# A change to a kernel

A Trainium2 kernel in Tile. Each change is traced through the code before it is run; then its result is given, and at the end why.

## The inputs

From the reference program:

~~~python
D_MODEL = 1024
BATCH = 1
SEQ = 512
DEPTH = 2
GRID_W = 64
CTX_LEN = 256
N_MIXERS = 2
N_ATTN_LAYERS = (DEPTH + 1) // 2
N_SSD_LAYERS = DEPTH // 2
EPS = 1e-6
HEAD_DIM = 64
N_HEADS = D_MODEL // HEAD_DIM
N_KV_HEADS = N_HEADS // 4
GQA_GROUP = N_HEADS // N_KV_HEADS
Q_DIM = N_HEADS * HEAD_DIM
KV_DIM = N_KV_HEADS * HEAD_DIM
QKV_DIM = Q_DIM + 2 * KV_DIM
Q_BLOCK = 128
ROPE_THETA = 10000.0
ROPE_AXIS_DIM = HEAD_DIM // 2
D_INNER = 2 * D_MODEL
SSM_HEAD_DIM = 64
N_SSM_HEADS = D_INNER // SSM_HEAD_DIM
N_SSM_GROUPS = 8
HEADS_PER_GROUP = N_SSM_HEADS // N_SSM_GROUPS
D_STATE = 128
D_CONV = 5
CHUNK = 128
GN = N_SSM_GROUPS * D_STATE
CONV_DIM = D_INNER + 2 * GN
SSD_IN_DIM = D_INNER + CONV_DIM + 2 * N_SSM_HEADS
D_FF = 2816
FFN_CONV = 3
kernel_name = "hybrid_gqa_ssd_prefix_dit_block"
~~~

The reference program's inputs, by name, type and shape:

~~~text
x: float32 [1, 512, 1024]
c: float32 [1, 1024]
ctx: float32 [1, 256, 1024]
c_ctx: float32 [1024]
ada_w: float32 [2, 1024, 6144]
ada_b: float32 [2, 6144]
norm_mix_w: float32 [2, 1024]
norm_ffn_w: float32 [2, 1024]
attn_w_qkv: float32 [1, 1024, 1536]
attn_q_norm: float32 [1, 64]
attn_k_norm: float32 [1, 64]
attn_w_o: float32 [1, 1024, 1024]
ssd_w_in: float32 [1, 1024, 6208]
ssd_conv_w: float32 [1, 5, 4096]
ssd_conv_b: float32 [1, 4096]
ssd_dt_bias_f: float32 [1, 8, 4]
ssd_dt_bias_b: float32 [1, 8, 4]
ssd_a_log_f: float32 [1, 8, 4]
ssd_a_log_b: float32 [1, 8, 4]
ssd_d: float32 [1, 8, 4]
ssd_norm_w: float32 [1, 2048]
ssd_w_out: float32 [1, 2048, 1024]
ffn_w_up: float32 [2, 1024, 5632]
ffn_conv_w: float32 [2, 3, 2816]
ffn_conv_b: float32 [2, 2816]
ffn_w_down: float32 [2, 2816, 1024]
~~~

## The kernel

This version passes the check below. Parts that the changes do not touch are left out, as marked.

~~~python
from contextlib import ExitStack
import numpy as np
import concourse.bass as bass
from concourse import mybir
P = 128
F32 = mybir.dt.float32
F32R = mybir.dt.float32r
AF = mybir.ActivationFunctionType
ALU = mybir.AluOpType
AX = mybir.AxisListType
PSUM = bass.MemoryType.PSUM
D = 1024
KT = D // P
L = 512
C = 256
T = L + C
HD = 64
NH = 16
NKV = 4
FF = 2816
NFT = FF // P
EPS = 1e-6
PC = {}
_n = 0
def _col(name, n):
    global _n
    PC[name] = _n
    _n += n
# ... lines 29 to 45 left out
NPAR = _n
CST_IDENT, CST_BLK, CST_SEL, CST_COS, CST_SIN = 0, 128, 130, 132, 132 + L
NCST = 132 + 2 * L
class Ctx:
    pass
def t3(g, name, dt=F32, n=T):
    return g.t3p.tile([P, n], dt, tag="t3", bufs=g.n3, name=name)
def t4(g, name, dt=F32):
    return g.p.tile([P, 1024], dt, tag="t4", bufs=10, name=name)
def _r(ap):
    return ap.bitcast(F32)
def split(g, src, hi, lo, lo_engine="dve", pin=False):
    nc = g.nc
    keep = g.tc.keep_in_program_order if pin else lambda i: i
    keep(nc.scalar.copy(hi, src))
    eng = nc.vector if lo_engine == "dve" else nc.gpsimd
    keep(eng.tensor_tensor(lo, src, _r(hi), ALU.subtract))
def load_w(g, dram, lo_engine="dve", pin=False):
    st = t4(g, "wst")
    wh = t4(g, "wh", F32R)
    wl = t4(g, "wl", F32R)
    g.nc.sync.dma_start(st, dram)
    split(g, st, wh, wl, lo_engine=lo_engine, pin=pin)
    return wh, wl
def mm3(g, w, outs, first, last):
    wh, wl = w
    mm = g.nc.tensor.matmul
    for out, (ah, al) in outs:
        mm(out, wh, ah, start=first, stop=False)
        mm(out, wh, al, start=False, stop=False)
    for out, (ah, al) in outs:
        mm(out, wl, ah, start=False, stop=last)
def ada(g, src, layer, chunks, m0, nm, big=True):
# ... lines 79 to 81 left out
    st = []
# ... lines 83 to 89 left out
    ps = Bank(g, "ps_ada")
# ... lines 91 to 95 left out
    tr = g.t3p.tile([P, 512], F32, tag="t2", bufs=6, name="ada_tr")[:, 0:n]
# ... lines 97 to 102 left out
def modulation(g, ps, layer, ch, m0, nm, nv=2):
    nc = g.nc
    c0 = PC[f"adab{layer}"] + ch * KT + m0
    md = g.mod[layer][ch][:, m0 : m0 + nm, :nv]
    nc.vector.tensor_tensor(md, ps, g.par[:, c0 : c0 + nm].unsqueeze(2).broadcast_to([P, nm, nv]), ALU.add)
    if ch in (1, 4):
        n0 = PC[("nmix" if ch == 1 else "nffn") + str(layer)] + m0
        nc.vector.scalar_tensor_tensor(g.moda[layer][ch][:, m0 : m0 + nm, :nv], md, 1.0,
                                       g.par[:, n0 : n0 + nm].unsqueeze(2).broadcast_to([P, nm, nv]),
                                       ALU.add, ALU.mult)
def ada_dve(g):
    nc = g.nc
    cb = g.t3p.tile([P, 2 * D], F32, name="cb")
    nc.sync.dma_start(cb, g.I["cflat"].broadcast_to([P, 2 * D]))
    follow(g, nc.scalar.activation(cb, cb, AF.Silu))
    for layer, ch, nv in [(0, 5, 2)] + [(1, ch, 2 if ch < 2 else 1) for ch in range(6)]:
        md = g.mod[layer][ch]
        for m in range(KT):
            w = g.t3p.tile([P, D], F32, tag="wada", bufs=3, name="wada")
            nc.sync.dma_start(w, g.I["adaT"][(ch + 1 if layer else 0) * KT + m])
            for v in range(nv):
                junk = g.t3p.tile([P, D], F32, tag="junk", bufs=1, name="junk")
# ... lines 125 to 128 left out
BREAK = object()
class Fill:
    def __init__(self):
        self.q, self.cool, self.left = [], {}, 0.0
    def add(self, gen):
        self.q.append(gen)
    def run(self, us):
        self.left = min(self.left, 0.0) + us
        self.cool = {g: n - 1 for g, n in self.cool.items() if n > 1}
        for g in list(self.q):
            while self.left > 0 and g not in self.cool:
                r = next(g, None)
                if r is None:
                    self.q.remove(g)
                    break
                if r is BREAK:
                    self.cool[g] = 3
                    self.left -= 1.0
                else:
                    self.left -= r
    def require(self, gen):
        for _ in gen:
            pass
        if gen in self.q:
            self.q.remove(gen)
    def drain(self):
        for g in self.q:
            for _ in g:
                pass
        self.q = []
def follow(g, bi):
    if g.last_act is not None:
        g.tc.add_manual_dep(bi.ins, g.last_act.ins.name, mybir.DependencyInfo(
            mybir.DependencyClass.NoSync, mybir.DependencyReason.DATA), reason="order of tables")
    g.last_act = bi
def ln_exp(g):
    follow(g, g.nc.scalar.preload_act_table_set("natural_log_exp_and_others"))
def rstd_rows(g, sq, n, cols, width, name, bank):
# ... lines 167 to 169 left out
    ps = bank(f"ss{name}")
    for t in range(nt):
        nc.tensor.matmul(ps[:, t * c : (t + 1) * c], sq[:, t * P : (t + 1) * P], cols, start=True, stop=True)
    small = lambda nm: g.p.tile([P, nt * c], F32, tag="rst", bufs=8, name=nm)
# ... lines 174 to 178 left out
    nc.vector.scalar_tensor_tensor(u, y, -0.5, u, ALU.mult, ALU.mult)
    rb = t3(g, f"rb{name}", n=n)
    wide = lambda v: v.unsqueeze(2).broadcast_to([P, nt * c, P // c])
    nc.vector.scalar_tensor_tensor(rb.rearrange("p (a b) -> p a b", b=P // c), wide(u), 1.5, wide(y), ALU.add, ALU.mult)
    yield BREAK
    out = []
    for t0 in range(0, nt, 4):
# ... lines 186 to 189 left out
def parts(x, a=0, b=1 << 30):
    x = x if isinstance(x, list) else [x]
    out, c = [], 0
    for ap in x:
        n = ap.shape[-1]
        lo, hi = max(a, c), min(b, c + n)
        if lo < hi:
            out.append((ap[:, lo - c : hi - c], lo - a, hi - a))
        c += n
    return out
def htiles(g, n, name):
    return tuple(g.p.tile([P, n], F32R, tag=f"h{n}", bufs=16, name=f"{p}{name}") for p in ("hh", "hl"))
def modulated(g, hl, x, rs, a, b, layer, ca, cb, v, m, pool=False):
    nc = g.nc
    n = b - a
    t = t3(g, "ht", n=n)
    for ap, c0, c1 in parts(x[m], a, b):
        nc.vector.scalar_tensor_tensor(t[:, c0:c1], ap, g.moda[layer][ca][:, m, v : v + 1], rs[:, c0:c1],
                                       ALU.mult, ALU.mult)
    bias = g.mod[layer][cb][:, m, v : v + 1]
    hi, lo = (h[:, a:b] for h in hl)
    if pool:
        nc.scalar.activation(t, t, AF.Identity, bias=bias)
        nc.scalar.copy(hi, t)
        nc.gpsimd.tensor_tensor(lo, t, _r(hi), ALU.subtract)
        return
    nc.scalar.activation(hi, t, AF.Identity, bias=bias)
    nc.vector.scalar_tensor_tensor(lo, t, bias, _r(hi), ALU.add, ALU.subtract)
SEGS = {1: [(1, 0, C)], 0: [(0, 0, L // 2), (0, L // 2, L)]}
def ending(streams):
    return [s for i in reversed(range(len(streams))) for s in SEGS[i]]
def S(g, name):
    return g.ps.tile([P, 1024], F32, tag="S", bufs=2, name=name)
def Bank(g, name):
    return g.ps.tile([P, 512], F32, tag="B", bufs=4, name=name)
class Norm:
    def __init__(self, g, layer, ca, cb, streams, name):
        self.g, self.a, self.name, self.streams = g, (layer, ca, cb), name, streams
        self.h = [[htiles(g, n, f"{name}{i}_{m}") for m in range(KT)] for i, (n, v) in enumerate(streams)]
        self.acc = {}
    def sq(self, seg, x, m):
        i, a, b = seg
        nc = self.g.nc
        sq = t3(self.g, f"sq{self.name}", n=b - a)
        for ap, c0, c1 in parts(x[i][m], a, b):
            nc.scalar.activation(sq[:, c0:c1], ap, AF.Square)
        if m in (0, 6):
            self.acc[seg, m] = sq
            return
        acc = self.acc[seg, 6 if m == 7 else 0]
        (nc.vector if m == 7 else nc.gpsimd).tensor_tensor(acc, acc, sq, ALU.add)
        if m == 7:
            nc.vector.tensor_tensor(acc, acc, self.acc[seg, 0], ALU.add)
    def gen(self, seg, x, lag=2):
        i, a, b = seg
        g, nc, n = self.g, self.g.nc, b - a
        for _ in range(lag):
# ... lines 247 to 249 left out
        for _ in range(lag):
            yield
        rs = t3(g, f"rs{self.name}", n=n)
        nc.scalar.copy(rs, next(rows)[0][:, :n])
        for m in range(KT):
            modulated(g, self.h[i][m], x[i], rs, a, b, *self.a, self.streams[i][1], m,
                      pool=m in ((1, 4) if a else (1, 3, 5, 7)))
            yield
def gemm_in(g, tiles, h, off, segs):
    for run in segs:
        for ps, w in tiles:
            for k in range(KT):
                ks = slice(k * P, (k + 1) * P)
                mm3(g, (w[0][:, ks], w[1][:, ks]),
                    [(ps[:, off[i] + a : off[i] + b], tuple(t[:, a:b] for t in h[i][k])) for i, a, b in run],
                    k == 0, k == KT - 1)
                yield
def firsts(g, *units):
    return [load_w(g, u) for u in units]
def first_tiles(g, ws, norm, bg):
    ends = ending(norm.streams)
    tiles = [(S(g, "ps_first"), w) for w in ws]
    for _ in gemm_in(g, tiles, norm.h, (0, L), [[s] for s in ends]):
        next(bg, None)
    for _ in bg:
        pass
    return [ps for ps, _ in tiles]
def attention(g, fill, X, late):
    nc, I = g.nc, g.I
    S64 = slice(0, 64), slice(64, 128)
    Bk, Sb = (lambda name: Bank(g, name)), (lambda name: S(g, name))
    t2 = lambda name, dt=F32: g.t3p.tile([P, 512], dt, tag="t2", bufs=6, name=name)
    g.h = [[htiles(g, n, f"a{i}_{m}") for m in range(KT)] for i, n in enumerate((L, C))]
    hl, hc = g.h
    kn = g.par[:, PC["kn"] : PC["kn"] + 1]
    ET = mybir.EngineType
# ... lines 286 to 291 left out
    def slab_tile(name):
        if not spare:
            return t3(g, name, F32R)
        tag, bufs, n = spare.pop(0)
        return g.t3p.tile([P, n], F32R, tag=tag, bufs=bufs, name=name)[:, :W6]
    def slab():
        k = len(slabs)
        slabs.append(None)
        st = t4(g, "wst")[:, :W6]
        nc.sync.dma_start(st, I["wslab"][k])
        yield
        slabs[k] = hi, lo = slab_tile("wsh"), slab_tile("wsl")
        split(g, st, hi, lo, lo_engine="pool" if k < 7 else "dve")
    loads = [slab() for _ in range(KT)]
    xs = [[X[:, m, c0:c1] for m in range(KT)] for c0, c1 in ((0, L), (L, T))]
    next(mods[0])
    next(loads[0])
    nc.sync.dma_start(g.cst, I["cst"][:, :CST_COS])
    for m in range(1, 5):
        next(mods[m])
        next(loads[m])
        if m == 2:
            for a in range(0, KT, 4):
                nc.sync.dma_start(X[:, a : a + 4, L:], I["ctxT"][a * P : (a + 4) * P].rearrange("(k p) t -> p k t", p=P))
    warm = Bk("warm")
    def warmth(n):
        for _ in range(n):
            nc.tensor.matmul(warm[:, :P], g.ones, g.ones, start=True, stop=True)
    warmth(38)
    acc = t3(g, "acc", n=L)
    for m in range(KT):
        sq = t2("sql") if m else acc
        nc.scalar.activation(sq, xs[0][m], AF.Square)
        if m:
            nc.vector.tensor_tensor(acc, acc, sq, ALU.add)
    norm = rstd_rows(g, acc, L, g.ones[:, :1], D, "a", Bk)
    g.qn8 = g.const.tile([P, 1], F32, name="qn8")
    nc.vector.tensor_scalar(g.qn8, g.par[:, PC["qn"] : PC["qn"] + 1], HD ** -0.5, None, ALU.mult)
    e = g.p.tile([P, 2 * KT], F32, name="silu")
# ... lines 331 to 338 left out
    rsl, _, _ = next(norm)
    next(mods[0])
    next(loads[0], None)
    modulated(g, hl[0], xs[0], rsl, 0, L, 0, 1, 0, 0, 0)
    rs_ps, rsl = rsl, t3(g, "rsl", n=L)
    nc.scalar.copy(rsl, rs_ps)
    pl = [Sb("ps_l") for _ in range(2)]
    pl = [pl[j // 2][:, (j % 2) * 512 : (j % 2) * 512 + 512] for j in range(4)] + [Bk("ps_l"), Bk("ps_l")]
    def k_step(m, j, out, h):
        ks = slice(j * P, (j + 1) * P)
        mm3(g, tuple(w[:, ks] for w in slabs[m]), [(out, h[m])], m == 0, m == KT - 1)
    for m in range(KT):
        if 1 <= m < KT - 5 + 1:
            next(mods[m + 5 - 1])
            next(loads[m + 5 - 1])
        if m == 1:
            sqc = t3(g, "sqc", n=C)
        if m in (1, 2):
            for a in range(4 * m - 4, 4 * m):
# ... lines 358 to 361 left out
        if m == 3:
            norm = rstd_rows(g, sqc, C, g.ones[:, :1], D, "a", Bk)
            next(norm)
        if m == 4:
            rsc = t3(g, "rsc", n=C)
            pt, _, _ = next(norm)
            nc.scalar.copy(rsc, pt[:, :C])
        for j in range(6):
            if m + 1 < KT and j == 0:
                next(mods[m + 1])
            k_step(m, j, pl[j], hl)
            if m + 1 < KT:
                if j == 0:
                    next(loads[m + 1], None)
                if j == 0 + 1:
                    next(mods[m + 1])
                    modulated(g, hl[m + 1], xs[0], rsl, 0, L, 0, 1, 0, 0, m + 1)
            if m >= 4 and j == 1:
                for a in (2 * m - 8, 2 * m - 7):
                    modulated(g, hc[a], xs[1], rsc, 0, C, 0, 1, 0, 1, a, pool=True)
    for _ in mods:
        next(_, None)
    man.__exit__(None, None, None)
    nc.sync.dma_start(g.cs, I["cst"][:, CST_COS:])
    raw = [t3(g, f"raw{j}") for j in range(6)]
    for j in range(6):
        nc.scalar.copy(raw[j][:, :L], pl[j])
    wv = []
    vt = [g.t3p.tile([P, NKV * HD], F32, name=f"v{t}") for t in range(T // P)]
    def values():
        for t in range(T // P):
            h, c0 = (hl, t * P) if t < 4 else (hc, t * P - L)
            ps = Bk("ps_v")
            for k in range(KT):
                w = tuple(w[:, (k % 4) * 256 : (k % 4 + 1) * 256] for w in wv[k // 4])
                ah, al = (a[:, c0 : c0 + P] for a in h[k])
                for i, (s, mv) in enumerate(((ah, w[0]), (ah, w[1]), (al, w[0]))):
                    nc.tensor.matmul(ps[:, :256], s, mv, start=k == 0 and i == 0, stop=k == KT - 1 and i == 2)
                yield 0.32
            nc.scalar.copy(vt[t], ps[:, :256])
    def normed(qs, gain, eng):
        sq = t3(g, "qsq")
        nc.scalar.activation(sq, qs, AF.Square)
        nc.scalar.activation(qs, qs, AF.Identity, scale=gain)
        sw = t2("qsw")
        for b in range(4):
            nc.sync.dma_start(sw[32 * (b ^ 1) : 32 * (b ^ 1) + 32], qs[32 * b : 32 * b + 32, :L])
        eng.tensor_tensor(qs[:, :L], qs[:, :L], g.cos, ALU.mult)
        eng.tensor_tensor(sw, sw, g.sin, ALU.mult)
        eng.tensor_tensor(qs[:, :L], qs[:, :L], sw, ALU.add)
        for r in rstd_rows(g, sq, T, g.blk, HD, "q", Bk):
            if r is not BREAK:
                pt, c0, c1 = r
                nc.vector.tensor_tensor(qs[:, c0:c1], qs[:, c0:c1], pt[:, : c1 - c0], ALU.mult)
            yield BREAK
    k2 = {}
    def keys(j, qs, eng):
        yield from normed(qs, kn, eng)
        nat = t3(g, f"kh{j}", F32R), t3(g, f"kl{j}", F32R)
        swp = t3(g, f"khs{j}", F32R), t3(g, f"kls{j}", F32R)
        split(g, qs, *nat)
        for a, b in zip(swp, nat):
            for e in range(2):
                nc.sync.dma_start(_r(a)[S64[e]], _r(b)[S64[1 - e]])
        k2[2 * j], k2[2 * j + 1] = (nat, swp), (swp, nat)
        yield 0
    qprep = {}
    def queries(p, qs, eng):
        if qs is None:
            w = load_w(g, I["wq"][p - 4], lo_engine="pool")
            yield BREAK
            qs = t3(g, "qs")
            for h, c0, n in ((hc, L, C), (hl, 0, L)):
                ps = Bk("ps_q")
                for k in range(KT):
                    ks = slice(k * P, (k + 1) * P)
                    mm3(g, (w[0][:, ks], w[1][:, ks]), [(ps[:, :n], h[k])], k == 0, k == KT - 1)
                    yield 3 * n / 2400
                nc.scalar.copy(qs[:, c0 : c0 + n], ps[:, :n])
            yield BREAK
        yield from normed(qs, g.qn8, eng)
        qprep[p] = t3(g, "qh", F32R), t3(g, "ql", F32R)
        split(g, qs, *qprep[p])
        yield 0
    onesr = g.const.tile([P, P], F32R, name="onesr")
    nc.scalar.copy(onesr, g.ones)
    id2 = g.const.tile([P, HD], F32, name="id2")
    for h in S64:
        nc.gpsimd.tensor_copy(id2[h], g.ident[h, h])
    small = lambda name, dt=F32: g.p.tile([P, 2, T // P], dt, tag="mx", bufs=4, name=name)
    class Pair:
        def __init__(self, p):
            self.p, self.kv = p, p // 2
            self.todo = []
        def maxima(self):
            qh, kh = qprep[self.p][0], [h for h, _ in k2[self.kv]]
            lat, ctx, mz = small("ma"), small("mb"), small("mz")
            def scores(ts, k0, n, out):
                ps = Sb("ps_m")
                for i, t in enumerate(ts):
                    for e in range(2):
                        nc.tensor.matmul(ps[:, 512 * e + n * i : 512 * e + n * i + n], qh[S64[e], t * P : (t + 1) * P],
                                         kh[e][S64[e], k0 : k0 + n], start=True, stop=True)
                nc.vector.reduce_max(out[:, :, ts[0] : ts[-1] + 1], ps.rearrange("p (e t k) -> p e t k", e=2, k=n),
                                     axis=AX.X, negate=True)
            scores((4, 5), L, C, lat)
            nc.vector.tensor_copy(ctx[:, :, 4:], lat[:, :, 4:])
            yield
            for t in (0, 2):
                scores((t,), 0, L, lat)
                yield
                scores((t + 1,), 0, L, lat)
                yield
                scores((t, t + 1), L, C, ctx)
                if t:
                    for e in range(2):
                        for h in range(2):
                            nc.vector.tensor_tensor(mz.rearrange("p h t -> p t h")[S64[e], :, h], lat[S64[h], e],
                                                    ctx[S64[h], e], ALU.min)
                    self.diag = g.t3p.tile([P, T], F32R, tag="mrow", bufs=2, name=f"diag{self.p}")
                    v = self.diag.rearrange("p (t h q) -> p t h q", h=2, q=64)
                    for h in range(2):
                        nc.vector.tensor_tensor(v[:, :, h], id2.unsqueeze(1).broadcast_to([P, T // P, 64]),
                                                mz[:, h].unsqueeze(2).broadcast_to([P, T // P, 64]), ALU.mult)
                yield
        def steps(self):
            (qh, ql), kk = qprep[self.p], k2[self.kv]
            po = acc = None
            o = g.t3p.tile([P, T], F32, tag="o", bufs=2, name=f"o{self.p}")
            def values(po, pr, t, off, n, first, last):
                v = vt[t][:, self.kv * HD : (self.kv + 1) * HD]
                for e in range(2):
                    nc.tensor.matmul(po[S64[e], :n], v, pr[:, 512 * e + off : 512 * e + off + n], start=first, stop=last)
            def final(po, ps, acc, out):
                n = out.shape[-1]
                for e in range(2):
                    nc.tensor.matmul(ps[S64[e], :n], g.ones[:, :HD], acc[:, n * e : n * e + n], start=True, stop=True)
                y, u = t2("y")[:, :n], t2("u")[:, :n]
                nc.scalar.activation(y, ps, AF.Ln)
                nc.scalar.activation(y, y, AF.Exp, scale=-1.0)
                nc.vector.tensor_tensor(out, po, y, ALU.mult)
                nc.vector.scalar_tensor_tensor(u, ps, -1.0, y, ALU.mult, ALU.mult)
                nc.vector.scalar_tensor_tensor(out, u, 2.0, out, ALU.add, ALU.mult)
            def later_lat(po, pr, t, acc):
                values(po, pr, t, 0, L, t == 0, t == 5)
                if t == 5:
                    final(po, Bk("ps_sum"), acc, o[:, :L])
            def later_ctx(pr, acc):
                pc = Bk("ps_oc")
                for t in range(2):
                    values(pc, pr, 4 + t, C * t, C, t == 0, t == 1)
                final(pc[:, :C], pc[:, C:], acc, o[:, L:])
                if self.p < 6:
                    nc.sync.dma_start(odram[self.p], o)
            prev = None
            for t in range(7):
                ps, pr = Sb("ps_s"), g.t3p.tile([P, 1024], F32, tag="pr", bufs=3, name="pr")
                for q0, n, k0, off in (((0, L, t * P, 0),) if t < 6 else ((L, C, L, 0), (L, C, L + P, C))):
                    q, k = slice(q0, q0 + n), slice(k0, k0 + P)
                    outs = [ps[:, 512 * e + off : 512 * e + off + n] for e in range(2)]
                    for i, (a, b) in enumerate(((0, qh), (1, qh), (0, ql))):
                        for e in range(2):
                            nc.tensor.matmul(outs[e], kk[e][a][S64[e], k], b[S64[e], q], start=i == 0, stop=False)
                    for e in range(2):
                        nc.tensor.matmul(outs[e], onesr[S64[e]], self.diag[S64[e], q], start=False, stop=True)
                nc.scalar.activation(pr, ps, AF.Exp)
                if t == 0:
                    po = Bk("ps_o")
                elif t == 1:
                    acc = g.t3p.tile([P, 1024], F32, tag="acc", bufs=1, name="acc")
                    nc.vector.tensor_tensor(acc, prev, pr, ALU.add)
                elif t < 6:
                    nc.vector.tensor_tensor(acc, acc, pr, ALU.add)
                else:
                    acc = t2("accc")
                    halves = pr.rearrange("p (e k q) -> p e k q", e=2, k=2)
                    nc.vector.tensor_tensor(acc.rearrange("p (e q) -> p e q", e=2), halves[:, :, 0], halves[:, :, 1], ALU.add)
                prev = pr
                yield (lambda t=t, pr=pr, po=po, acc=acc: later_lat(po, pr, t, acc)) if t < 6 else (
                    lambda pr=pr, acc=acc: later_ctx(pr, acc))
            g.o.append(o)
    early = [keys(0, raw[0], nc.vector), queries(0, raw[1], nc.vector)]
    for n, j in enumerate((0, 1, 2, 4, 5, 3)):
        ps = Bk("ps_c")
        for k in range(KT):
            k_step(k, j, ps[:, :C], hc)
        nc.scalar.copy(raw[j][:, L:], ps[:, :C])
        if n in (1, 3):
            wv.append(load_w(g, I["wv"][len(wv)], pin=True))
        for i in {1: "k", 2: "q", 3: "kk", 4: "qqk", 5: "q"}.get(n, ""):
            next(early[i == "q"])
    vals = values()
    for gen in early:
        for _ in gen:
            next(vals)
            next(vals)
    qgen = {p: queries(p, raw[{1: 2, 2: 4, 3: 5}[p]] if p < 4 else None, nc.gpsimd) for p in range(1, 8)}
    kgen = keys(1, raw[3], nc.gpsimd)
    g.oT = []
    odram = [g.dp.tile([P, T], F32, name=f"odram{p}") for p in range(6)]
    def osplit(p):
        hl_, hc_ = htiles(g, L, f"ol{p}"), htiles(g, C, f"oc{p}")
        o = g.o[p]
        if p < 6:
            o = t3(g, f"od{p}")
            nc.sync.dma_start(o, odram[p])
        split(g, o[:, :L], *hl_)
        split(g, o[:, L:T], *hc_)
        g.oT.append((hl_, hc_))
    adas = list(fill.q)
    fill.q = [kgen if o == "k" else adas.pop(0) if o == "a" else qgen[int(o)] for o in "123a4k5a6a7aaa"]
    g.o = []
    pairs = [Pair(p) for p in range(NH // 2)]
    m = pairs[0].maxima()
    for i, _ in enumerate(vals):
        if i % 5 == 2:
            next(m, None)
        if i % 6 == 5:
            next(qgen[1], None)
    for _ in m:
        pass
    late_step = None
    for p in range(NH // 2):
        m = iter(())
        if p < 7:
            fill.require(qgen[p + 1])
            if p == 3:
                fill.require(kgen)
            m = pairs[p + 1].maxima()
        us = 1.75 if p < 6 else 2.9
        for t, todo in enumerate(pairs[p].steps()):
            next(m, None)
            if late_step:
                late_step()
            late_step = todo
            if t == 0:
                if p == 6:
                    for i in range(5):
                        osplit(i)
                    late()
            if p == 7 and t == 3:
                osplit(5)
                osplit(6)
            fill.run(us)
    late_step()
    osplit(7)
def down(g, ws, acts, gate, streams, x, order, norm=None, ms=range(KT), side=iter(())):
    nc = g.nc
    bg = iter(())
    for group in order:
        for m in ms:
            cols = slice(m * P, (m + 1) * P)
            ps = [(i, a, b, Bank(g, f"ps_d{i}")[:, : b - a]) for i, a, b in group]
            for i, a, b, o in ps:
                for k, (wh, wl) in enumerate(ws):
                    mm3(g, (wh[:, cols], wl[:, cols]), [(o, tuple(t[:, a:b] for t in acts[k][i]))],
                        k == 0, k == len(ws) - 1)
            for i, a, b, o in ps:
                for ap, c0, c1 in parts(x[i][m], a, b):
                    v = streams[i][1]
                    nc.vector.scalar_tensor_tensor(ap, o[:, c0:c1], gate[:, m, v : v + 1], ap, ALU.mult, ALU.add)
                if norm:
                    norm.sq((i, a, b), x, m)
            next(bg, None)
            next(side, None)
        if norm:
            for _ in bg:
                pass
            bg = norm.gen(group[0], x, 2)
    return bg
def ffn(g, layer, streams, x, h, first, nxt=None, side=iter(()), after=()):
    nc, I = g.nc, g.I
    ns = len(streams)
    tot = sum(n for n, _ in streams)
    off = [0, L]
    cw = [g.par[:, PC[f"fw{layer}{t}"] : PC[f"fw{layer}{t}"] + NFT] for t in range(3)]
    cb = g.par[:, PC[f"fb{layer}"] : PC[f"fb{layer}"] + NFT]
    whole = [[(i, 0, n) for i, (n, _) in enumerate(streams)]]
    def gemm(t):
        if t % NFT == 0:
            ps = first[t // NFT]
        else:
            w = load_w(g, I["wup"][layer, t])
            if t % NFT == 1:
                out = []
                for i in range(ns):
                    ps = Bank(g, "ps_up1")
                    for _ in gemm_in(g, [(ps, w)], h, (0, 0), [[s] for s in whole[0] if s[0] == i]):
                        pass
                    out.append((ps, [i]))
                return [(ps[:, : streams[i][0]], off[i], off[i] + streams[i][0], i) for ps, (i,) in out]
            ps = S(g, "ps_up")
            for _ in gemm_in(g, [(ps, w)], h, off, [[s] for s in whole[0]]):
                pass
        return [(ps[:, :tot], 0, tot, None)]
    def up(f):
        pg = gemm(f)
        cv = t3(g, "cv", n=tot)
        w0, w1, w2 = (c[:, f : f + 1] for c in cw)
        for ps, a, b, _ in pg:
# ... lines 662 to 667 left out
        follow(g, nc.scalar.activation(cv, cv, AF.Silu))
        some = (2, 2, 2, 3)[f] if ns > 1 and f < 4 else 1
        for _ in range(some):
            next(side, None)
        pu = gemm(NFT + f)
        for _ in range(some):
            next(side, None)
        hd = t3(g, "hd", n=tot)
        for ps, a, b, _ in pu:
            nc.vector.tensor_tensor(hd[:, a:b], cv[:, a:b], ps, ALU.mult)
        hi, lo = t3(g, "hdh", F32R, n=tot), t3(g, "hdl", F32R, n=tot)
        split(g, hd, hi, lo)
        return [(hi[:, off[i] : off[i] + streams[i][0]], lo[:, off[i] : off[i] + streams[i][0]]) for i in range(ns)]
    gate = g.mod[layer][5]
    segs, f = [], 0
    for n in [3] + [2] * 8 + [3] if nxt else [2] * 11:
        segs.append(range(f, f + n))
        f += n
    acts, pend, wf = {}, None, []
    def flush(fs, order, norm=None, after=None):
        ws = [load_w(g, I["wdown"][layer, f * P : (f + 1) * P]) for f in fs]
        if after:
            wf.extend(firsts(g, *after))
        return down(g, ws, [acts.pop(f) for f in fs], gate, streams, x, order, norm, side=side)
    for fs in segs:
        for j, f in enumerate(fs):
            acts[f] = up(f)
            if j == 0 and pend:
                flush(pend, whole)
        pend = fs
    for _ in side:
        pass
    if nxt:
        ln_exp(g)
    return flush(pend, [[s] for s in ending(streams)], nxt, after), wf
def ssd(g, x, norm, wf, bg, close):
    nc, I, tc = g.nc, g.I, g.tc
# ... lines 705 to 708 left out
    pool = lambda n, **k: ph.enter_context(tc.tile_pool(name=n, bufs=1, **k))
    dp = pool("dram", space=bass.MemoryType.DRAM)
    xd = dp.tile([D, L], F32, name="xd")
    for m in range(KT):
        nc.sync.dma_start(xd[m * P : (m + 1) * P], x[0][m])
    close()
    g.t3p, g.n3 = pool("pt"), 9
    TW = L + 2 + C
    t3 = lambda g, nm, dt=F32: g.t3p.tile([P, TW], dt, tag="t3", bufs=g.n3, name=nm)
    t2 = lambda nm, dt=F32, n=512: g.t3p.tile([P, n], dt, tag="t2", bufs=39, name=nm)
    small = lambda nm, shape: g.t3p.tile(shape, F32, name=nm)
    tok = lambda t: slice(t * P + (2 if t >= 4 else 0), (t + 1) * P + (2 if t >= 4 else 0))
    def gemm(w, streams):
        ps = S(g, "ps_in")
        for _ in gemm_in(g, [(ps, w)], h, (0, L), [[(i, 0, (L, C)[i])] for i in streams]):
            pass
        return ps
    H2 = 64
    ps = ps_dt
# ... lines 728 to 730 left out
    TH = T // 2
    r64 = lambda nm: t3(g, nm)[:, :TH]
    e, u, d0, dt = r64("dte"), r64("dtu"), r64("dtd"), r64("dt")
    for i in range(2):
        hs, src = slice(i * H2, (i + 1) * H2), ps[i * H2 : (i + 1) * H2, i * TH : (i + 1) * TH]
        nc.scalar.activation(e[hs], src, AF.Abs, bias=par("dtb", 0)[hs])
        nc.scalar.activation(dt[hs], src, AF.Relu, bias=par("dtb", 0)[hs])
# ... lines 738 to 752 left out
    for i in range(0, P, H2):
        f, b = slice(i, i + 32), slice(i + 32, i + 64)
        nc.vector.tensor_tensor_scan(acs[f], msk[f], la[f], 0.0, ALU.mult, ALU.add)
        nc.vector.tensor_tensor_scan(acs[b, ::-1], msk[b], la[b, ::-1], 0.0, ALU.mult, ALU.add)
    follow(g, nc.scalar.activation(la, acs, AF.Exp))
    ad, ead = dp.tile([H2, L], F32, name="ad"), dp.tile([H2, L], F32, name="ead")
    for dst, src in ((ad, acs), (ead, la)):
        nc.sync.dma_start(dst[:, :TH], src[:H2])
        nc.sync.dma_start(dst[:, TH:], src[H2:, : L - TH])
    raws = [small(f"raw{i}", [P, TW + 4]) for i in range(2)]
    for r in raws:
        for c0 in (0, L + 2, TW + 2):
            nc.vector.memset(r[:, c0 : c0 + 2], 0.0)
    raw_n = [0]
    late = []
    def conv(ps, j, both, cv):
        raw = raws[raw_n[0] % 2]
        raw_n[0] += 1
        n = TW if both else L
        nc.scalar.copy(raw[:, 2 : 2 + L], ps[:, :L])
        if both:
            nc.scalar.copy(raw[:, L + 4 : L + 4 + C], ps[:, L:T])
        nc.scalar.activation(cv, raw[:, 2 : 2 + n], AF.Identity, scale=par("sw2", j), bias=par("sb", j))
        for tap in (0, 1, 3, 4):
            i = nc.vector.scalar_tensor_tensor(cv, raw[:, tap : tap + n], par(f"sw{tap}", j), cv, ALU.mult, ALU.add)
            while late:
                g.tc.add_manual_dep(i.ins, late.pop().ins.name, mybir.DependencyInfo(
# ... lines 780 to 782 left out
    class Group:
        pass
    def inproj(gi):
        G = Group()
        ld = lambda i: load_w(g, I["win"][6 * gi + i])
        G.x = []
        for j in range(2):
            ps = ps_x0 if gi == j == 0 else gemm(ld(j), (1, 0))
            G.x.append(conv(ps, 2 * gi + j, True, t3(g, "xf")))
            yield G
        for name, i, st in (("B", 2, (1, 0)), ("C", 3, (0,))):
            ps = gemm(ld(i), st)
            yield None
            setattr(G, name, conv(ps, 8 * i + gi, i == 2, t3(g, "Bf") if i == 2 else t2("Cf")))
            yield G
        G.z = []
        for j in range(2):
            ps = gemm(ld(4 + j), (0,))
            z = t2("z")
            follow(g, nc.scalar.activation(z, ps[:, :L], AF.Silu))
            G.z.append(z)
            yield G
    c4 = lambda ap: ap.rearrange("p (c t) -> p c t", t=P)
    gated = []
    acc = [None]
    def core(gi, G):
        xt = g.t3p.tile([P, nt, 256], F32, tag="xt", bufs=1, name="xt")
        for t0, t1 in ((0, 2), (2, 4), (4, nt)):
            pt = Bank(g, "ps_xt")
            for t in range(t0, t1):
                for j in range(2):
                    c0 = (t - t0) * 256 + j * P
                    nc.tensor.transpose(pt[:, c0 : c0 + P], G.x[j][:, tok(t)], g.ident)
            nc.scalar.copy(xt[:, t0:t1].rearrange("p a b -> p (a b)"), pt[:, : (t1 - t0) * 256])
        yield
        Bt = t3(g, "Bt")
        for t0, t1 in ((0, 4), (4, nt)):
            pt = Bank(g, "ps_bt")
            for t in range(t0, t1):
                nc.tensor.transpose(pt[:, (t - t0) * P : (t - t0 + 1) * P], G.B[:, tok(t)], g.ident)
            nc.scalar.copy(Bt[:, t0 * P : t1 * P], pt[:, : (t1 - t0) * P])
        def weighted(d, t0, t1):
            w = t3(g, "xw")[:, : (t1 - t0) * 256].rearrange("p (t r q) -> p t r q", r=4, q=HD)
            h0 = d * 32 + 4 * gi
            nc.vector.tensor_tensor(w, xt[:, t0:t1].rearrange("p t (r q) -> p t r q", q=HD),
                                    dw[:, t0:t1, h0 : h0 + 4].unsqueeze(3).broadcast_to([P, t1 - t0, 4, HD]), ALU.mult)
            return {t: w[:, t - t0].rearrange("p r q -> p (r q)") for t in range(t0, t1)}
        st = []
        def state(i, xw):
            ps = Bank(g, "ps_st")
# ... lines 833 to 838 left out
            if i == 0:
                nc.scalar.copy(hn, ps)
            else:
                nc.gpsimd.tensor_tensor(hn.rearrange("p (d r q) -> p d r q", d=2, r=4),
                                        st[-1].rearrange("p (d r q) -> p d r q", d=2, r=4),
                                        dec[:, i, :, 4 * gi : 4 * gi + 4].unsqueeze(3).broadcast_to([P, 2, 4, HD]),
                                        ALU.mult)
                nc.vector.tensor_tensor(hn, hn, ps, ALU.add)
            st.append(hn)
        xw = [weighted(0, 4, 6), weighted(1, 4, 6)]
        yield
        pc = Bank(g, "ps_cb")
        for c in range(4):
            cs = slice(c * P, (c + 1) * P)
            nc.tensor.matmul(pc[:, cs], G.B[:, cs], G.C[:, cs], start=True, stop=True)
        cb = t2("cb")
        nc.scalar.copy(cb, pc)
        state(0, xw)
        xw = [weighted(0, 0, 3), weighted(1, 1, 4)]
        W = []
        for r in range(4):
            hd = 4 * gi + r
            E = []
            for d in range(2):
                row = d * 32 + hd
                e = t2("E")
                nc.sync.dma_start(e, ad[row : row + 1, :].broadcast_to([P, L]))
                nc.gpsimd.affine_select(c4(e), c4(e), pattern=[[0, 4], [1 - 2 * d, P]], compare_op=ALU.is_ge,
                                        fill=-1e30, base=0, channel_multiplier=2 * d - 1)
                for c in range(4):
                    cs = slice(c * P, (c + 1) * P)
                    follow(g, nc.scalar.activation(e[:, cs], e[:, cs], AF.Exp, bias=nacs[:, c, row : row + 1]))
                    if d == 0:
                        nc.scalar.activation(e[:, cs], e[:, cs], AF.Identity, scale=dtT[:, c, row : row + 1])
                if d:
                    nc.gpsimd.tensor_tensor(c4(e), c4(e), dtT[:, :4, row : row + 1].broadcast_to([P, 4, P]), ALU.mult)
                E.append(e)
            nc.vector.tensor_tensor(E[0], E[0], E[1], ALU.add)
            W.append(E[0])
        yield
        for i in range(1, 4):
# ... lines 880 to 883 left out
        for pr in range(2):
            ec = []
            for d in range(2):
                e = t2("ec")
                for k in range(2):
                    row = d * 32 + 4 * gi + 2 * pr + k
                    nc.sync.dma_start(e[64 * k : 64 * k + 64], ead[row : row + 1, :].broadcast_to([64, L]))
                ec.append(e)
            for d in range(2):
                po = Bank(g, "ps_yo")
                for c in range(4):
                    s = st[3 - c if d else c]
                    c0 = d * 256 + pr * P
                    nc.tensor.matmul(po[:, c * P : (c + 1) * P], s[:, c0 : c0 + P], G.C[:, c * P : (c + 1) * P],
                                     start=True, stop=True)
                late.append(nc.vector.tensor_tensor(ec[d], ec[d], po, ALU.mult))
            nc.gpsimd.tensor_tensor(ec[0], ec[0], ec[1], ALU.add)
            py = Bank(g, "ps_y")
            for c in range(4):
                cs = slice(c * P, (c + 1) * P)
                for e in range(2):
                    r = 2 * pr + e
                    nc.tensor.matmul(py[64 * e : 64 * e + 64, cs], xt[:, c, r * HD : (r + 1) * HD], W[r][:, cs],
                                     start=True, stop=True)
            y = G.x[pr][:, :L]
            late.append(nc.vector.scalar_tensor_tensor(y, y, par("sd", 2 * gi + pr), py, ALU.mult, ALU.add))
            nc.vector.tensor_tensor(y, y, ec[0], ALU.add)
            nc.vector.tensor_tensor(G.z[pr], G.z[pr], y, ALU.mult)
            sq = t2("ysq")
            nc.scalar.activation(sq, G.z[pr], AF.Square)
            if acc[0] is None:
                acc[0] = sq
            else:
                nc.gpsimd.tensor_tensor(acc[0], acc[0], sq, ALU.add)
            gated.append(G.z[pr])
            yield
    prev = iter(())
    for gi in range(8):
        i = -1
        for G in inproj(gi):
            if G is None:
                next(prev, None)
                continue
# ... lines 927 to 964 left out
    xn = [[g.p.tile([P, C], F32, tag="h256", bufs=16, name=f"x{m}{i}") for i in range(2)] for m in range(KT)]
# ... lines 966 to 969 left out
    def ysplit():
        j = len(ys)
        w = par("snw", j)
        hi, lo = htiles(g, L, f"y{j}") if j < 8 else (t2("yh", F32R), t2("yl", F32R))
        nc.scalar.activation(hi, gated[j], AF.Identity, scale=w)
        nc.vector.scalar_tensor_tensor(lo, gated[j], w, _r(hi), ALU.mult, ALU.subtract)
        ys.append((hi, lo))
    gate = g.mod[1][2]
    rs = t2("rsy")
    def add_out(m, ps, a, b):
        t = t2("wot")
        nc.vector.scalar_tensor_tensor(t[:, a:b], ps, gate[:, m, 0:1], rs[:, a:b], ALU.mult, ALU.mult)
        for ap, c0, c1 in parts(xn[m], a, b):
            nc.vector.tensor_tensor(ap, ap, t[:, a + c0 : a + c1], ALU.add)
    po = [S(g, "ps_wo") for _ in range(2)]
    pm = [po[i // 2][:, (i % 2) * 512 : (i % 2) * 512 + L] for i in range(4)]
    def m_tile(m, ws, ps, a, b, ks, bg=iter(())):
        for k in ks:
            c0 = (k % 8) * P
            mm3(g, tuple(w[:, c0 : c0 + P] for w in ws[k // 8]), [(ps, tuple(t[:, a:b] for t in ys[k]))],
                k == 0, k == 15)
            if k % 2:
                next(bg, None)
# ... lines 993 to 1027 left out
        _, a, b = seg
# ... lines 1029 to 1033 left out
        for _ in bg:
# ... lines 1035 to 1039 left out
def body(nc, tc, I, out, dbg=None):
    g = Ctx()
    g.nc, g.tc, g.I = nc, tc, I
    g.last_act, g.tables = None, False
    es = ExitStack()
    pool = lambda n, st=es, **k: st.enter_context(tc.tile_pool(name=n, bufs=1, **k))
    g.const, g.p = pool("const"), pool("p")
    g.ps = g.t3p = None
    phx, pha = ExitStack(), ExitStack()
    X = pool("x", phx).tile([P, KT, T], F32, name="X")
    g.t3p, g.n3 = pool("pa", pha), 18
    g.dp = pool("adram", pha, space=bass.MemoryType.DRAM)
    g.ps = pool("ps", space=PSUM)
    cst = g.cst = g.const.tile([P, CST_COS], F32, name="cst")
    g.cs = g.t3p.tile([P, 2 * L], F32, name="cs")
    g.cos, g.sin = g.cs[:, :L], g.cs[:, L:]
    g.par = g.const.tile([P, NPAR], F32, name="par")
# ... lines 1057 to 1061 left out
    g.ones = g.const.tile([P, P], F32, name="ones")
    nc.vector.memset(g.ones, 1.0)
    g.sc32 = g.const.tile([P, KT, 32], F32, name="sc32")
# ... lines 1065 to 1067 left out
    g.mod = [[g.const.tile([P, KT, 2], F32, name=f"mod{i}{c}") for c in range(6)] for i in range(2)]
    g.moda = [{c: g.const.tile([P, KT, 2], F32, name=f"moda{i}{c}") for c in (1, 4)} for i in range(2)]
    fill = Fill()
# ... lines 1071 to 1074 left out
    def project(fs):
        ws = [load_w(g, I["w_o"][f * P : (f + 1) * P]) for f in fs]
        yield 0
        for i in range(2):
            for m in range(KT):
                down(g, ws, [g.oT[f] for f in fs], g.mod[0][2], streams, x, [[(i, 0, streams[i][0])]], ms=[m])
                yield 3 * len(fs) * streams[i][0] / 2400
    def late():
        for fs in ((0, 1, 2), (3, 4), (5, 6, 7))[:-1]:
            fill.add(project(fs))
# ... lines 1085 to 1095 left out
    def dump():
        for m in range(KT):
            for i in range(2):
                nc.sync.dma_start(out[m * P : (m + 1) * P, i * L : i * L + streams[i][0]], x[i][m])
        return phf.close(), phx.close(), es.close()
# ... lines 1101 to 1106 left out
    def close():
        phf.close()
        phx.close()
# ... lines 1110 to 1115 left out
        for ap, c0, c1 in parts(x[0][m]):
# ... lines 1117 to 1119 left out
def host(inputs):
    f = {k: np.asarray(v) for k, v in inputs.items()}
    ct = np.ascontiguousarray
    def tilesM(w):
        return ct(w.reshape(KT, P, -1, P).transpose(2, 1, 0, 3)).reshape(-1, P, KT * P)
    par = np.zeros((P, NPAR), np.float32)
    def put(name, v):
        v = np.ascontiguousarray(v).reshape(-1, P).T
        par[:, PC[name] : PC[name] + v.shape[1]] = v
# ... lines 1129 to 1140 left out
    for nm, key in (("alog", "ssd_a_log"), ("dtb", "ssd_dt_bias")):
        par[:, PC[nm]] = np.tile(np.concatenate([f[key + "_f"][0].reshape(-1), f[key + "_b"][0].reshape(-1)]), 2)
# ... lines 1143 to 1149 left out
    par[:, PC["qn"]] = np.tile(f["attn_q_norm"][0][perm], 2)
    par[:, PC["kn"]] = np.tile(f["attn_k_norm"][0][perm], 2)
# ... lines 1152 to 1167 left out
    cst[:, CST_COS : CST_COS + L] = np.tile(cos, (4, 1))
# ... lines 1169 to 1177 left out
        "wq": tilesM(wqkv[:, 4 * P : NH * HD]),
# ... lines 1179 to 1187 left out
def kernel(**inputs):
# ... lines 1189 to 1193 left out
    aps = {
        k[3:]: nc.dram_tensor(k, a.shape, mybir.dt.from_np(a.dtype), kind="ExternalInput").ap()
        for k, a in arrays.items()
    }
    out = nc.dram_tensor("out_dram", (D, L), F32, kind="ExternalOutput").ap()
# ... lines 1199 to 1203 left out
~~~

## The check

Each version is built for the chip and then run in the instruction-level simulator with its race detector on. The run must end, and the outputs must be finite and agree with the reference within bounds. A version can fail by a data race, a semaphore race, a deadlock, NaN or inf, wrong values, a read of memory that it has not written, or a refusal by the build. The simulator fills memory that was never written with NaN and refuses most reads of bytes that still belong to an earlier tile. Tile gives a tile its slot at its first write; tiles of one tag take their slots in the order in which the code first writes them, while other ready work may be reordered; a deadlock over slots is found when the kernel is built.

## Change 1, to the kernel above

~~~diff
--- before.py
+++ after.py
@@ -426,19 +426,24 @@
         k2[2 * j], k2[2 * j + 1] = (nat, swp), (swp, nat)
         yield 0
     qprep = {}
-    def queries(p, qs, eng):
-        if qs is None:
-            w = load_w(g, I["wq"][p - 4], lo_engine="pool")
-            yield BREAK
-            qs = t3(g, "qs")
-            for h, c0, n in ((hc, L, C), (hl, 0, L)):
-                ps = Bk("ps_q")
-                for k in range(KT):
-                    ks = slice(k * P, (k + 1) * P)
-                    mm3(g, (w[0][:, ks], w[1][:, ks]), [(ps[:, :n], h[k])], k == 0, k == KT - 1)
-                    yield 3 * n / 2400
-                nc.scalar.copy(qs[:, c0 : c0 + n], ps[:, :n])
-            yield BREAK
+    qraw = {p: raw[j] for p, j in ((0, 1), (1, 2), (2, 4), (3, 5))}
+    def qproj(p):
+        st = t4(g, "wst")
+        nc.sync.dma_start(st, I["wq"][p - 4])
+        yield
+        w = t4(g, "wh", F32R), t4(g, "wl", F32R)
+        split(g, st, *w, lo_engine="pool")
+        yield
+        qs = qraw[p] = t3(g, "qs")
+        for h, c0, n in ((hc, L, C), (hl, 0, L)):
+            ps = Bk("ps_q")
+            for k in range(KT):
+                ks = slice(k * P, (k + 1) * P)
+                mm3(g, (w[0][:, ks], w[1][:, ks]), [(ps[:, :n], h[k])], k == 0, k == KT - 1)
+                yield 3 * n / 2400
+            nc.scalar.copy(qs[:, c0 : c0 + n], ps[:, :n])
+    def queries(p, eng):
+        qs = qraw[p]
         yield from normed(qs, g.qn8, eng)
         qprep[p] = t3(g, "qh", F32R), t3(g, "ql", F32R)
         split(g, qs, *qprep[p])
@@ -540,7 +545,7 @@
                 yield (lambda t=t, pr=pr, po=po, acc=acc: later_lat(po, pr, t, acc)) if t < 6 else (
                     lambda pr=pr, acc=acc: later_ctx(pr, acc))
             g.o.append(o)
-    early = [keys(0, raw[0], nc.vector), queries(0, raw[1], nc.vector)]
+    early = [keys(0, raw[0], nc.vector), queries(0, nc.vector)]
     for n, j in enumerate((0, 1, 2, 4, 5, 3)):
         ps = Bk("ps_c")
         for k in range(KT):
@@ -555,7 +560,7 @@
         for _ in gen:
             next(vals)
             next(vals)
-    qgen = {p: queries(p, raw[{1: 2, 2: 4, 3: 5}[p]] if p < 4 else None, nc.gpsimd) for p in range(1, 8)}
+    qgen = {p: queries(p, nc.gpsimd) for p in range(1, 8)}
     kgen = keys(1, raw[3], nc.gpsimd)
     g.oT = []
     odram = [g.dp.tile([P, T], F32, name=f"odram{p}") for p in range(6)]
@@ -568,8 +573,40 @@
         split(g, o[:, :L], *hl_)
         split(g, o[:, L:T], *hc_)
         g.oT.append((hl_, hc_))
-    adas = list(fill.q)
-    fill.q = [kgen if o == "k" else adas.pop(0) if o == "a" else qgen[int(o)] for o in "123a4k5a6a7aaa"]
+    adas, fill.q = list(fill.q), []
+    items = [adas.pop(0) if o == "a" else qproj(int(o)) for o in "a4a567aaaa"]
+    tails = []
+    def stream():
+        for it in items[:2]:
+            next(it)
+        yield
+        for i, it in enumerate(items):
+            if i + 2 < len(items):
+                next(items[i + 2])
+            if i + 1 < len(items) and i + 1 in (1, 3, 4, 5):
+                next(items[i + 1])
+            if i in (1, 3, 4, 5):
+                yield from it
+            else:
+                next(it)
+                tails.append([2, it])
+                yield 1.95
+    def spread(us):
+        nonlocal owed
+        for e in list(tails):
+            e[0] -= 1
+            if e[0] == 0:
+                for _ in e[1]:
+                    pass
+                tails.remove(e)
+        owed += us
+        while owed > 0:
+            r = next(side, None)
+            if r is None:
+                return
+            owed -= r
+    owed, side = 0.0, stream()
+    prep = {0: qgen[3], 1: kgen, 2: qgen[4], 3: qgen[5], 4: qgen[6], 5: qgen[7]}
     g.o = []
     pairs = [Pair(p) for p in range(NH // 2)]
     m = pairs[0].maxima()
@@ -578,17 +615,24 @@
             next(m, None)
         if i % 6 == 5:
             next(qgen[1], None)
-    for _ in m:
-        pass
+        if i in (12, 26, 30, 34):
+            next(qgen[2], None)
+        if i == 20:
+            next(side)
+    for gen in (m, qgen[1], qgen[2]):
+        for _ in gen:
+            pass
     late_step = None
     for p in range(NH // 2):
         m = iter(())
         if p < 7:
-            fill.require(qgen[p + 1])
-            if p == 3:
-                fill.require(kgen)
             m = pairs[p + 1].maxima()
-        us = 1.75 if p < 6 else 2.9
+        if p == 6:
+            for _ in side:
+                pass
+            for _, gen in tails:
+                for _ in gen:
+                    pass
         for t, todo in enumerate(pairs[p].steps()):
             next(m, None)
             if late_step:
@@ -602,7 +646,15 @@
             if p == 7 and t == 3:
                 osplit(5)
                 osplit(6)
-            fill.run(us)
+            if p < 6:
+                if t in (0, 3, 4, 5):
+                    next(prep[p])
+                if t == 6:
+                    for _ in prep[p]:
+                        pass
+                spread(1.04)
+            else:
+                fill.run(2.9)
     late_step()
     osplit(7)
 def down(g, ws, acts, gate, streams, x, order, norm=None, ms=range(KT), side=iter(())):
~~~

### Trace

1. The diff, hunk by hunk.
   - `queries` loses its projection. A new `qproj(p)` does the load (tag t4), the split, two `Bk("ps_q")` groups and `qs` (tag t3). `qraw` maps p to its raw tile.
   - `early` and `qgen` drop the raw argument.
   - `fill.q` is emptied. `items`, `tails`, `stream()`, `spread()`, `prep` now drive six ada generators, q4 to q7 and the keys.
   - The `vals` loop also advances `qgen[2]`, and calls `next(side)` at i == 20. The drain covers m, q1 and q2.
   - The pair loop drops `fill.require`, and drains `side` and `tails` at p == 6.
   - Each step of p < 6 advances `prep[p]` and `spread(1.04)`; later pairs keep `fill.run(2.9)`.

2. Names and generator counts. `adas, fill.q = list(fill.q), []` evaluates its right side first. The old string "123a4k5a6a7aaa" has six a's, and "a4a567aaaa" also has six, at 0, 2, 6, 7, 8, 9; the q items sit at 1, 3, 4, 5, matching both tuples. `nonlocal owed` finds `owed` as a local of `attention`, bound before the first `spread`. Each tails entry is a two-element list, so `for _, gen in tails` unpacks.

3. Does `next(prep[p])`, which has no default, run out? T is 768, so nt = 6: `rstd_rows` gives BREAK and then a tuple for t0 = 0 and t0 = 4, so `normed` yields three times and the final `yield 0` makes four. The `early` loop also calls each of its generators four times without a default ("k", "kk", "k" and "q", "qq", "q"). The calls at t = 0, 3, 4, 5 therefore fit, and t == 6 finishes the generator.

4. Stages of `qproj`. Trip i = 0 starts item 2 and calls item 1 a second time (split of q4). Trip 1 starts q5, then `yield from` runs q4. Trip 2 starts q6 and splits q5. Trip 3 starts q7 and splits q6; trip 4 splits q7. Each q item has consumed both its bare yields before `yield from`. The one bare yield of `stream` goes to `next(side)` at i == 20, so `spread` sees only numbers and does not mistake None for the end. The early generators are already exhausted, so `vals` gives 48 trips and i == 20 and i == 34 occur.

5. Ada's body is partly left out. The printed `mods` calls suggest a load, a matmul and a tail stage, but whether ada has the two yields that `stream` needs, and how many t4 tiles it holds, cannot be read here.

6. Are queries and keys ready before use? Projection costs 8·3·256/2400 + 8·3·512/2400 = 7.68, and ada 1.95. Ends on the stream clock: q4 9.63, q5 19.26, q6 26.94, q7 34.62. `queries(4)` begins at pair 2, after 14 steps (14.56); `queries(5)` after 21 (21.84); `queries(6)` after 28 (29.12); `queries(7)` after 35 (36.4). Each final `nc.scalar.copy(qs...` is resumed before that. `maxima` of p+1 runs in pair p: q1 and q2 are drained before the loop, q3 is made in pair 0 and needed in pair 2, q4 is made in pair 2 and needed in pair 3, and q5, q6, q7 each arrive one pair ahead. `k2[2]` is first needed in pair 3 and is made in pair 1. No KeyError and no unwritten read follows.

7. Could the t3 tag (18 slots) deadlock, since both key sets now overlap longer?
   - Vals loop: keys 4, q0 2, raw[2..5] 4, then sq and rb for two generators: 14 before the split outputs, which follow the death of those temporaries.
   - Pair 0, t = 5: keys 4, q0 to q2 6, raw3, raw5, new qh/ql 2, qs4: 15.
   - Pair 1, t = 5: keys 4, q1 to q3 6, raw3, qs4, four new key tiles: 16.
   - qs5 first appears at 14.14, step 14 (pair 1, t = 6), after q1's last matmul: 14.
   - Pair 2: keys 8, q2 and q3 4, qs4, qs5 = 14, with sq and rb 16, and again 16 at the qh/ql split. qs6 comes at 21.82, at t = 6, after qs4 is gone.
   - Pair 3: 8 + q3, q4 4 + qs5, qs6 = 14, peak 16; qs7 waits until 29.5, when the first key set is finished.
   Peak 16 of 18 over these stages, so program order itself is a feasible slot order there.

8. PSUM tag B, 4 slots. `po` lives from t = 1 to the late step at t = 6, which adds `ps_sum`. An open `ps_q` makes three, and a pending `ps_ada`, if it still holds its bank, four. The row-norm bank of `prep` is consumed by the multiply before `normed` yields, and at t = 3, 4, 5 it replaces `ps_sum`: po, ps_q, pt and at most a ps_ada = 4. Can two ada banks be open with `ps_q`? Consecutive ada items occur only from item 6 on, after q7's `nc.scalar.copy`. A pending tail lasts two calls and an item nearly two steps, so, if a pending tail still holds its bank, at most two ada banks overlap: po, ps_sum and two ada = 4. Tight, but not over. `later_ctx` takes one bank, after `po` was consumed by `final`. S is used as before.

9. t4, 10 slots. At i == 20: wv hi/lo 4, one wst, plus ada0. In trip 3: wh5, wl5, wst6 being split into wh6, wl6, and wst7: 6. Trip 6 onward holds up to three ada loads. The initial phase keeps five `mods` loads and five slab wst in flight, but the exact tag of an ada load is unseen.

10. Do h tiles get reused early? `osplit` takes h512/h256 slots of `hl`/`hc` at p == 6, t == 0. The q projections reading them are finished by `for _ in side: pass` ahead of that pair's steps. `late()` also comes after the ada drain, so `g.mod[0][2]` is ready for `project`. Was `fill.q` needed in between? It is empty until `late()` refills it, and only p ≥ 6 calls `fill.run`.

11. Operand legality. `split(..., lo_engine="pool")` runs GpSimd on SBUF tiles, and the PSUM copy out of `ps_q` stays on ScalarE; the Trainium skill's PSUM page bars only GpSimd and DMA there. The two matmul groups of a projection use separate bank tiles, each opened with `start=k == 0`, so interleaved work cannot clear their bits. The arithmetic per value is unchanged, so accuracy should hold.

12. Weighing: no certain fault was found. The riskiest access is `qs = qraw[p]` for p ≥ 4, closed by the 1.04 budget of step 6, where each copy is issued before `next(prep[p])`. Residual risk lies in the unseen ada stages and the tight four banks. The forecast is a pass.

Verdict before the run: it passes the check (chance of passing: 83 in 100).

### Result

The version passed the check. It also gave the right result on a Trainium2 chip.

## Why change 1 passed

A near version read memory that it had not written, or went out of bounds:

~~~text
RuntimeError: Attempt to read data for sbuf tensor moda04_99 (id: 25) accessed memory that's uninitialized
~~~

From that version to this one:

~~~diff
--- before.py
+++ after.py
@@ -575,5 +575,5 @@
         g.oT.append((hl_, hc_))
     adas, fill.q = list(fill.q), []
-    items = [adas.pop(0) if o == "a" else qproj(int(o)) for o in "a4a567aaa"]
+    items = [adas.pop(0) if o == "a" else qproj(int(o)) for o in "a4a567aaaa"]
     tails = []
     def stream():
~~~

The easiest break was losing a background generator. `adas, fill.q = list(fill.q), []` removes every ada generator from the queue, and only `adas.pop(0)` in building `items` puts one back to work. One left in `adas` is never advanced, and later `fill.run` calls cannot find it.

The old string "123a4k5a6a7aaa" has six a's, and `"a4a567aaaa"` also has six. Both positional tuples `(1, 3, 4, 5)` still point at the four `qproj` items. Each ada item gets one early `next`, a second in `next(it)`, and is finished through `tails`. Before pair 6, `for _ in side` and the loop over `tails` empty the rest.

The near version's `"a4a567aaa"` has five a's, so the sixth generator is never popped: it stays in `adas` and is dropped. Its message names `moda04`, the layer 0, chunk 4 tile that `modulation` writes under `if ch in (1, 4)` and `modulated` reads through `g.moda[layer][ca]`. Likely the dropped generator wrote part of that tile; the list that fills `fill.q` is left out. Since one letter is the only difference, the message ties to it. The rule about unwritten bytes comes from the check and the message; the count comes from the code.

The trace in hindsight. The forecast was right. Step 2 decided it by counting six a's in both strings.

Step 1, "Each step of p < 6 advances `prep[p]`": the code does so only at t = 0, 3, 4, 5 and, to finish, 6. Step 8, "at t = 3, 4, 5 it replaces `ps_sum`": by step 3's own yields, the row-norm banks come at t = 0 (`ss`), 3 and 4; t = 5 only splits. Step 11, "bars only GpSimd and DMA": the PSUM page also denies TensorE reads.

Steps 5, 8 and 9 rested on ada's left-out lines, step 3 partly on those of `rstd_rows`. The pass settles that the ada stages fit and slots did not deadlock; it does not confirm their bank counts.

To carry over. When a change empties a work queue and rebuilds the schedule from a string, count that every generator taken out is put back and run to its end before its result is read.
